# A change to a kernel

A Trainium2 kernel in Tile. Each change is traced through the code before it is run; then its result is given, and at the end why.

## The inputs

From the reference program:

~~~python
D_MODEL = 1024
BATCH = 1
SEQ = 256
DEPTH = 1
CHUNK = 64
Q_BLOCK = 128
EPS = 1e-6
DA_HEADS = 8
DA_HEAD_DIM = 64
DA_WIDTH = DA_HEADS * 2 * DA_HEAD_DIM
ROPE_THETA = 10000.0
ML_HEADS = 4
ML_WIDTH = D_MODEL
ML_HEAD_DIM = ML_WIDTH // ML_HEADS
CONV_WIDTH = 4
D_FF = 2816
FFN_RES = 0.5
N_MOD = 9
DEPTH_2 = 2
N_A_LAYERS = DEPTH_2 // 2
N_B_LAYERS = DEPTH_2 - N_A_LAYERS
A_HEADS = 8
A_HEAD_DIM = 128
A_WIDTH = A_HEADS * A_HEAD_DIM
A_CONV = 4
A_CHUNK = 64
B_HEADS = 16
B_GROUPS = 2
B_HPG = B_HEADS // B_GROUPS
B_HEAD_DIM = 64
B_WIDTH = B_HEADS * B_HEAD_DIM
N_BRANCH = 3
L_CMP = 32
CMP_STRIDE = 16
CMP_HIDDEN = 256
L_SLC = 64
N_SEL = 16
WINDOW = 512
Q_BLOCK_2 = 64
NUM_BUCKETS = 32
MAX_DISTANCE = 128
NEG_INF = -1e30
SEL_BOOST = 1e9
_drawn_inputs = setup_inputs
def setup_inputs(seed=0):
    out = dict(first_inputs(seed))
    for name, value in second_inputs(seed + 1).items():
        if name != "x":
            out[name + "_2"] = value
    return out
def setup_inputs(seed=0):
    import zlib
    import numpy as np
    out = dict(_drawn_inputs(seed))
    spreads = {}
    factors = {'lambda_q1': 8.0,
     'lambda_q2': 2.896,
     'g_subln': 4.116,
     'conv_b': 7.572,
     'ml_skip': 7.213,
     'g_mlnorm': 6.043,
     'g_ff2': 2.91,
     'rel_bias_2': 5.956,
     'ada_b_2': 3.386,
     'norm_g_2': 8.0,
     'a_onorm_g_2': 8.0,
     'kv_norm_g_2': 8.0,
     'cmp_pos_k_2': 8.0,
     'cmp_pos_v_2': 8.0,
     'cmp_k_w1_2': 4.665,
     'cmp_k_w2_2': 4.783,
     'final_g_2': 2.9}
    for name, (base, spread) in spreads.items():
        noise = np.random.default_rng([zlib.crc32(name.encode()), seed]).standard_normal(out[name].shape)
        drawn = base * np.exp(spread * noise) if base else spread * noise
        out[name] = __import__('jax').numpy.asarray(drawn.astype(out[name].dtype))
    for name, factor in factors.items():
        out[name] = (out[name] * factor).astype(out[name].dtype)
    return out
~~~

## The kernel

This version passes the check below. Parts that the changes do not touch are left out, as marked.

~~~python
import math
from contextlib import ExitStack, contextmanager, nullcontext
import numpy as np
import concourse.bass as bass
import concourse.tile as tile
from concourse import mybir
from concourse._compat import with_exitstack
F32 = mybir.dt.float32
F32R = mybir.dt.float32r
AF = mybir.ActivationFunctionType
OP = mybir.AluOpType
AX = mybir.AxisListType.X
P = 128
T = 256
D = 1024
KD = D // P
FF = 2816
KF = FF // P
NEG = -1e30
# ... lines 20 to 22 left out
def _stream(w):
    w = np.asarray(w)
    k, n = w.shape[0] // P, w.shape[1] // P
    if k == KD:
        t = w.reshape(k, P, n // 2, 2, P).transpose(2, 0, 3, 1, 4)
    else:
        t = w.reshape(k, P, n, P).transpose(2, 0, 1, 3)
    t = t.reshape(n * k, P, P)
    return np.ascontiguousarray(t.reshape(-1, 16, P, P).transpose(0, 2, 1, 3).reshape(-1, P, 16 * P))
def _wide(w, nc_, kc):
    w = np.asarray(w)
    k, n = w.shape[0] // P, w.shape[1]
    t = w.reshape(k // kc, kc, P, n // nc_, nc_).transpose(3, 0, 2, 1, 4)
    return np.ascontiguousarray(t.reshape(-1, P, kc * nc_))
# ... lines 37 to 48 left out
def _pad(v, at=0):
# ... lines 50 to 52 left out
def _constants():
# ... lines 54 to 58 left out
    cos, sin = np.cos(ang).astype(np.float32), np.sin(ang).astype(np.float32)
    c["cos"] = np.tile(cos, (4, 1))
# ... lines 61 to 65 left out
        same = (i[:, None] // (2 * b) == i[None, :] // (2 * b))
# ... lines 67 to 69 left out
    c["id16"] = np.tile(np.eye(16).reshape(1, 256), (P, 1))
    c["sel8"] = i[:, None] % 32 == np.arange(8)[None, :]
# ... lines 72 to 74 left out
    c["cok"] = ok.T.reshape(2, P, 16).transpose(1, 0, 2).reshape(P, 32)
    c["cneg"] = np.where(c["cok"] > 0, 0.0, NEG)
    c["bd"] = 0.5 * (i[:, None] // 16 == np.arange(8)[None, :])
    c["gsel"] = np.concatenate([i[:, None] % 32 == 4 + np.arange(32)[None, :], i[:, None] % 32 == np.arange(4)[None, :]],
# ... lines 79 to 85 stand in the diff
    nf = np.maximum(n, 1).astype(np.float32)
    large = 16 + (np.log(nf / np.float32(16)) / np.float32(math.log(8.0)) * np.float32(16)).astype(np.int32)
    return np.where(n < 16, n, np.minimum(large, 31))
def _bias_constants():
    d = 255 - np.arange(384)
    hot = (_bucket(d)[None, :] == np.arange(32)[:, None]) & (d >= 0)
    neg = np.where(d < 0, -NEG, 0.0)
    dc = np.arange(T)[None, :] - (16 * np.arange(15)[:, None] + 31)
    hc = (_bucket(dc)[None] == np.arange(32)[:, None, None]) & (dc >= 0)
    hcp = np.zeros((4, 32, 4, T), np.float32)
    for j in range(15):
# ... lines 97 to 103 stand in the diff
for _n, _w in CST_SPEC:
    CST[_n] = (_o, _w)
    _o += _w
NCST = _o
ADA_ORDER = [2, 4, 3, 5, 7, 6, 8, 10, 9, 11, 13, 12, 14]
def pack(inp):
    g = {k: np.asarray(v) for k, v in inp.items()}
    a = {}
    a["xT"] = np.ascontiguousarray(g["x"][0].T.reshape(KD, P, T).transpose(1, 0, 2))
    def col(*ws):
        return np.concatenate(ws, 1)
    for s in "12":
        wg = g[f"w{s}_gate"][0].reshape(D, KF, P)
        wu = g[f"w{s}_up"][0].reshape(D, KF, P)
# ... lines 118 to 130 left out
    wif = g["w_if"][0].reshape(3 * KD, P, 8)
# ... lines 132 to 141 left out
    a["wba"] = np.ascontiguousarray(ba.reshape(KD, P, P).transpose(1, 0, 2).reshape(1, P, KD * P))
    q, k, v = (aw[:, 1024 * i:1024 * i + 1024].reshape(D, 8, P) for i in range(3))
# ... lines 144 to 147 left out
    a["wqkv"] = _stream(np.concatenate(order, 1))
    a["wz"] = _stream(aw[:, 3072:4096])
    a["wao"] = _stream(g["a_out_w_2"][0])
    kv = g["kv_w_2"].reshape(D, 6, 2, 64)
    a["wkvk"] = _stream(np.concatenate([kv[:, 0].reshape(D, P), kv[:, 1].reshape(D, P), kv[:, 2, 0], kv[:, 4, 0],
                                        kv[:, 2, 1], kv[:, 4, 1]], 1))
# ... lines 154 to 160 stand in the diff
        a["cw1" + n] = np.ascontiguousarray(g[f"cmp_{n}_w1_2"].reshape(2, 8, P, 256).transpose(0, 2, 1, 3)
                                            .reshape(2, P, 2048))
    a["cw2"] = np.ascontiguousarray(np.stack([g["cmp_k_w2_2"], g["cmp_v_w2_2"]]).reshape(2, 2, P, 64)
                                    .transpose(2, 0, 1, 3))
# ... lines 165 to 167 left out
    a["rel"] = rel.reshape(P, 64)
    a["wada"] = np.ascontiguousarray(g["w_ada"][0].T.reshape(72, P, D))
    a["wada2"] = np.ascontiguousarray(g["ada_w_2"].transpose(0, 2, 1).reshape(48, P, D))
    a["cs"] = np.ascontiguousarray(np.concatenate([g["c"], g["c_2"]], 0))
# ... lines 172 to 191 left out
def tile_kernel(ctx: ExitStack, tc: tile.TileContext, a, stages=ALL, dbg=None):
# ... lines 193 to 195 left out
    wp = ctx.enter_context(tc.tile_pool(name="weights", bufs=2))
# ... lines 197 to 201 left out
    def big(sp, name, dt=F32, n=KD, w=T, tag=None):
        return sp.tile([P, n, w], dt, name=name, tag=tag or name)
# ... lines 204 to 207 left out
    def bank(name, ring, shape=(P, 512)):
        i = turn[ring] = turn.get(ring, -1) + 1
        b = rings[ring][i % len(rings[ring])]
        return pp.tile(list(shape), F32, name=name, tag=f"b{b}", bufs=1)
    def mmbank(name="mm", tag="mm"):
        return bank(name, tag, (P, 2, T))
    def pbank(name, tag, bufs, shape=(P, 512)):
        return bank(name, tag, shape)
# ... lines 216 to 222 left out
    last = {}
# ... lines 224 to 228 left out
    def C(n):
        o, w = CST[n]
        t, o0 = next((t_, l_) for l_, r_, t_ in reversed(held) if l_ <= o < r_)
        return t[:, o - o0:o - o0 + w]
# ... lines 233 to 252 left out
    RAW = 5
# ... lines 254 to 260 left out
    def ada_row():
        t = ap.tile([P, D], F32, name="crow")
        src = a["cs"][len(csrc):len(csrc) + 1]
        nc.sync.dma_start(t, bass.AP(tensor=src.tensor, offset=src.offset, ap=[[0, P], [1, D]]))
        csrc.append(t)
    def first_row():
        nc.scalar.activation(epsc, epsc, AF.Silu)
        nc.vector.memset(epsc, EPS)
        c1 = wp.tile([1, D], F32, name="c1", tag="raw", bufs=RAW)
# ... lines 270 to 272 left out
        ps = [bank("pc1", "ot") for _ in range(2)]
# ... lines 274 to 303 left out
        bias = lambda k, w: V("ada_b_2", i // 8 * 8 - 72 + k, w) if l else V("b_ada", i // 8 * 8 + k, w)
# ... lines 305 to 342 left out
    def wblock(src, half=None, behind=()):
# ... lines 344 to 367 left out
        last["PE"] = nc.tensor.matmul(out, wl[:, o:o + P], xh[k], start=False, stop=stop, skip_group_check=True)
    def gemm(src, nblk, x, consumer, kt=KD, tag="mm", order=None, alone=None):
        if kt == KD:
            order = order or list(range(KD))
            for b in range(nblk):
                wb = wblock(src[b])
                if alone and b == nblk - 1:
                    for n in range(2):
                        ps = mmbank(tag=tag)
                        for k in order:
                            mm3(ps[:, 0], wb[k // 4], (2 * (k % 4) + n) * P, x, k, k == order[0], k == order[-1])
                        alone(2 * b + n, ps[:, 0])
                    return
                ps = mmbank(tag=tag)
                for k in order:
                    for n in range(2):
                        mm3(ps[:, n], wb[k // 4], (2 * (k % 4) + n) * P, x, k, k == order[0] and n == 0, k == order[-1])
                consumer(2 * b, ps)
            return
        ps = None
        blk = None
        for t in range(nblk * 16):
            if t % 16 == 0:
                blk = wblock(src[t // 16])
            n, k = divmod(t, kt)
            by_one = alone and n >= nblk * 16 // kt - 2
            if k == 0 and (n % 2 == 0 or by_one):
                ps = mmbank()
            mm3(ps[:, 0 if by_one else n % 2], blk[t % 16 // 8], t % 8 * P, x, k, k == 0, k == kt - 1)
            if k == kt - 1 and by_one:
                alone(n, ps[:, 0])
            elif k == kt - 1 and n % 2 == 1:
                consumer(n - 1, ps)
    def gemm_x(src, nblk, x, consumer):
        xh, xl = x
        for j in range(nblk // 2):
            ps = [mmbank().rearrange("p a b -> p (a b)") for _ in range(2)]
            for b in range(2):
                for hf, (wh, wl) in enumerate(wblock(src[2 * j + b])):
                    for kk in range(2):
                        k = 4 * b + 2 * hf + kk
                        for i, (x_, w_) in enumerate(((xh, wh), (xh, wl), (xl, wh))):
                            for t in range(2):
                                nc.tensor.matmul(ps[t], x_[k][:, t * P:(t + 1) * P], w_[:, kk * 512:(kk + 1) * 512],
                                                 start=(k == 0 and i == 0), stop=(k == KD - 1 and i == 2),
                                                 skip_group_check=True)
            for t in range(2):
                consumer(j, t, ps[t])
# ... lines 416 to 421 left out
    def bcast_cols(ps, r, idx, dst0=0):
        for j, c_ in enumerate(idx):
# ... lines 424 to 444 left out
        ps = pbank("pss", "ss", 1)
# ... lines 446 to 448 left out
    def open_norm(weights=None, ring="ss"):
# ... lines 450 to 466 left out
        def close(ready=None):
            ps = pbank("pss", ring, 1)
            cols = [(n * t + j, t, j) for j in reversed(range(n)) for t in range(2)]
            for x, lastly in ((acc, False), ([acc[n]] * n, True)):
                for o, t, j in cols:
                    nc.tensor.matmul(ps[:, o:o + 1], x[j][:, t * P:(t + 1) * P],
                                     weights(KD - 1) if lastly and j else ones[:, 0:1],
                                     start=not lastly and o == cols[0][0], stop=lastly and o == cols[-1][0],
                                     skip_group_check=True)
# ... lines 476 to 483 left out
    def norm_parts(hh, rb, A, S, name="u", pool=None):
# ... lines 485 to 519 left out
    def after(*engines):
        with ExitStack() as st_:
            for e in engines:
                if e in last:
                    st_.enter_context(tc.issue_after(last[e].ins))
            yield
# ... lines 526 to 528 left out
    def ffn(st, gu, dn, A, S, G, extra=None, head=None, weights=None, silu=None):
        ada_rate[0] = 1.0 if head is not None else 1.4
        sp = st.enter_context(tc.tile_pool(name="ffn", bufs=1))
        rb, _ = rms() if head is None else first_norm(sp, silu)
# ... lines 533 to 577 left out
        gemm(dn, 11, (ghk, glk), kt=KF, **resid(G))
    def mix(st):
        sp = st.enter_context(tc.tile_pool(name="mix", bufs=1))
        wk = st.enter_context(tc.tile_pool(name="mixw", bufs=1))
        rb, _ = rms()
        u = norm_u(h, rb, lambda k: dv("A2", k), lambda k: mod(3, k))
        constants(sp, "cos", "mneg")
        with after("u7D", "u7A"):
# ... lines 586 to 589 left out
            lc = sp.tile([P, 8], F32, name="lc")
            for j in range(2):
                nc.vector.scalar_tensor_tensor(lt, lam4[:, 2 * j], 1.0, lam4[:, 2 * j + 1], op0=OP.mult, op1=OP.mult,
                                               accum_out=lc[:, j:j + 1])
# ... lines 594 to 602 stand in the diff
        nc.sync.dma_start(wif, a["wif"])
        xmh = big(sp, "xmh", F32R)
        xml = big(sp, "xml", F32R)
# ... lines 606 to 608 left out
        def cons_xm(n, ps):
            s2 = slice(n, n + 2)
            nc.scalar.copy(xmh[:, s2], ps)
            nc.vector.tensor_sub(xml[:, s2], ps, xmh[:, s2].bitcast(F32))
            for j in range(2):
                i = n + j
                cv = small("cv", pool=wk, bufs=3, tag="t1")
                nc.scalar.activation(cv, ps[:, j], AF.Identity, bias=V("conv_b", i), scale=V("conv_w", 24 + i))
# ... lines 617 to 622 left out
        qr = [sp.tile([P, T], F32, name=f"qr{i}", tag=f"ya{i}") for i in range(8)]
        kr = [sp.tile([P, T], F32, name=f"kr{i}", tag=f"yb{i}") for i in range(8)]
        def cons_rope(n, ps, dst, scale):
            raw = wk.tile([P, 2, T], F32, name="rraw", bufs=4, tag="t2a")
            nc.scalar.activation(raw, ps, AF.Copy, scale=scale)
            sw = wk.tile([P, 2, T], F32, name="rsw", bufs=3, tag="t2b")
            for b in range(4):
                o = 32 * (b ^ 1)
                nc.scalar.dma_start(sw[32 * b:32 * b + 32], raw[o:o + 32])
            nc.vector.tensor_mul(raw, raw, C("cos")[:, None, :].to_broadcast([P, 2, T]))
            nc.vector.tensor_mul(sw, sw, C("sin")[:, None, :].to_broadcast([P, 2, T]))
            for j in range(2):
                nc.vector.tensor_add(dst[n + j], raw[:, j], sw[:, j])
        ada_rate[0] = 0.2
# ... lines 637 to 643 stand in the diff
        ml = {}
        for typ, nm, tag in ((2, "v", "xm"), (0, "q", "xmh"), (1, "k", "xml")):
            x_ = (tiles(xmh), tiles(xml)) if nm == "v" else (tiles(xch), tiles(xcl))
# ... lines 647 to 649 left out
            for hd in range(4):
                ps = mmbank()
                for k in range(2):
                    for n in range(2):
                        mm3(ps[:, n], w[hd // 2], (hd % 2 * 4 + k * 2 + n) * P, x_, 2 * hd + k, k == 0 and n == 0,
                            k == 1)
                nc.scalar.copy(d_[:, 2 * hd:2 * hd + 2], ps)
        gpp = pbank("gpp", "sc", 2)
# ... lines 658 to 665 left out
        nc.tensor.matmul(gpr[:36, :T], C("gsel"), gpart, start=True, stop=True)
# ... lines 667 to 671 left out
        nc.scalar.activation(r2, r2, AF.Exp, scale=-1.0)
        nc.scalar.activation(r2, r2, AF.Ln, bias=1.0)
# ... lines 674 to 678 left out
        nc.scalar.activation(r2, r2, AF.Exp, scale=-1.0)
# ... lines 680 to 690 left out
        for hd in range(4):
# ... lines 692 to 704 left out
        for hd in range(4):
            pb = pbank("mpb", "ot", 2)
            nc.tensor.matmul(pb[:, :T], C("ident")[0:4, hd:hd + 1].to_broadcast([4, P]), r0, start=True, stop=True)
            w = small("mw", w=384, pool=wk, bufs=4, tag="t2a")
            nc.vector.scalar_tensor_tensor(w[:, 0:T], pb[:, 0:T], mcol[:, hd:hd + 1], C("mneg"), op0=OP.add,
                                           op1=OP.min)
            nc.vector.scalar_tensor_tensor(w[:, T:], pb[:, P:T], mcol[:, 4 + hd:5 + hd], C("mneg")[:, :P], op0=OP.add,
                                           op1=OP.min)
            nc.scalar.activation(w, w, AF.Exp)
            qk = pbank("mqk", "sc", 2)
# ... lines 715 to 731 left out
        for hd in range(4):
            w = ws[hd]
            num = pbank("mnum", "sc", 2, (P, 2, T))
            for e in range(2):
                c0 = hd * T + e * P
                nc.tensor.matmul(num[:, e], vt[:, 0, c0:c0 + P], w[:, 0:T], start=True, stop=False,
                                 skip_group_check=True)
                nc.tensor.matmul(num[:, e, P:], vt[:, 1, c0:c0 + P], w[:, T:], start=False, stop=True,
                                 skip_group_check=True)
            nc.scalar.copy(hcell[:, 2 * hd:2 * hd + 2], num)
# ... lines 742 to 744 left out
            for t in range(2):
                colsum(12 + 4 * t + hd, sq[:, t * P:(t + 1) * P])
        nc.vector.scalar_tensor_tensor(dr, stat[:, 12:20], 1.0 / T, de, op0=OP.mult, op1=OP.add)
# ... lines 748 to 787 stand in the diff
            nc.tensor.matmul(po[:, P:T], va[:, 1, hd * P:(hd + 1) * P], at[:, T:], start=False, stop=True,
                             skip_group_check=True)
            o = sp.tile([P, T], F32, name=f"o32_{hd}", tag=f"ya{hd}")
            nc.scalar.copy(o, po[:, :T])
            sq = small("dsq", pool=wk, bufs=3, tag="t1")
# ... lines 793 to 795 left out
            o32.append(o)
# ... lines 797 to 799 left out
        def gate(d_, i, b):
            gemm(a["wgo"][4 * i + b:4 * i + b + 1], 1, u,
# ... lines 802 to 819 left out
        for hd in range(8):
# ... lines 821 to 825 left out
        for b in range(4):
# ... lines 827 to 832 left out
            for hd in (2 * b, 2 * b + 1):
# ... lines 834 to 837 left out
                yh = sp.tile([P, T], F32R, name=f"yah{hd}", tag=f"yb{hd}")
# ... lines 839 to 865 left out
    def delta(st, fin):
        sp = st.enter_context(tc.tile_pool(name="delta", bufs=1))
        wk = st.enter_context(tc.tile_pool(name="deltaw", bufs=1))
        dp = st.enter_context(tc.tile_pool(name="deltad", bufs=1, space=bass.MemoryType.DRAM))
        NB = 2
        constants(sp, "mneg", "sel8")
        ident = C("ident")
# ... lines 873 to 875 left out
        else:
            rb, _ = rms()
# ... lines 878 to 882 left out
        def cons_qkv(n, ps):
            hd = n // 2
            if hd < 8:
                src = (hd, 8 + hd)
                dst = [q8[:, hd], k8[:, hd]]
            else:
                src = (n, n + 1)
# ... lines 890 to 898 left out
            th = wk.tile([P, 2, T], F32, name="th", bufs=2)
# ... lines 900 to 912 left out
        ps = mmbank()
# ... lines 914 to 982 left out
        def prep(hd):
            q_, k_ = q8[:, hd], k8[:, hd]
# ... lines 985 to 988 left out
            X = wk.tile([P, T], F32, name="X", bufs=2)
# ... lines 990 to 1001 left out
            m_ = sp.tile([P, 2, 2, P], F32, name=f"MA{hd}")
# ... lines 1003 to 1064 left out
        zs = big(sp, "zs")
# ... lines 1066 to 1069 left out
        TU = [wk.tile([P, 2, 2, P], F32, name=f"TU{i}") for i in range(8)]
        for g in range(2):
            hs = range(4 * g, 4 * g + 4)
            if g == 1:
# ... lines 1074 to 1083 left out
                gemm(a["wz"][3:4], 1, u, lambda n, ps: nc.scalar.copy(zs[:, 6 + n:8 + n], ps), tag="ot")
            for hd in hs:
                for c_ in range(2):
                    nc.vector.tensor_mul(TU[hd][:, c_].rearrange("p t (a b) -> p t a b", a=8),
                                         TC[:, :, 8 * g + 4 * c_ + hd % 4, None, :].to_broadcast([P, 2, 8, 16]),
                                         bd16[:, None].to_broadcast([P, 2, 8, 16]))
            for lev in (16, 32):
                for hd in hs:
                    tu = TU[hd]
                    pP = pbank("pP", "sc", 2, (P, 2, P))
                    for c_ in range(2):
# ... lines 1095 to 1105 stand in the diff
                pP = pbank("pP", "sc", 2, (P, 2, 64))
                for c_ in range(2):
                    nc.tensor.matmul(pP[hi, c_], MA[hd][lo, c_, 0, hi], tu[lo, c_, 0, lo], start=True, stop=True)
                Pm = wk.tile([P, 2, P], F32, name="Pm", bufs=NB)
                nc.scalar.copy(Pm[hi, :, lo], pP[hi])
                pT = pbank("pT", "ot", 2, (P, 2, 64))
                for c_ in range(2):
                    nc.tensor.matmul(pT[lo, c_], Pm[hi, c_, lo], tu[hi, c_, 1, hi], start=True, stop=True)
                nc.scalar.activation(tu[lo, :, 1, hi], pT[lo], AF.Copy, scale=-1.0)
        vn2 = sp.tile([P, 2, 8, P], F32, name="vn2", tag="q8")
        S1 = [wk.tile([P, 4, P], F32, name="S1", tag="cv", bufs=2) for _ in range(2)]
        def step(left, right, put):
            for g in range(2):
                pn = pbank("pn", "sc", 2, (P, 4, P))
# ... lines 1120 to 1136 left out
        for hd in range(8):
# ... lines 1138 to 1154 left out
        yh, yl = [], []
        for hd in range(8):
# ... lines 1157 to 1169 left out
    dq = ctx.enter_context(tc.tile_pool(name="bias", bufs=1, space=bass.MemoryType.DRAM))
    dTB = dq.tile([16, 16, 384], F32, name="dTB")
    dCB = dq.tile([P, 512], F32, name="dCB")
    def biases(sp):
# ... lines 1174 to 1201 left out
        nc.vector.tensor_scalar(gw[:, 8:16], gw[:, 8:16], EPS, None, op0=OP.add)
# ... lines 1203 to 1205 left out
    def nsa(st):
        sp = st.enter_context(tc.tile_pool(name="nsa", bufs=1))
        wk = st.enter_context(tc.tile_pool(name="nsaw", bufs=1))
        ident = C("ident")
        constants(sp, "cok", "sel30")
        rb, _ = rms([("sq",), ("rmsA", "rmsD"), ("s3A", "s3D"), ("s7A", "s7D")])
        su = norm_u(h, rb, lambda k: V("kv_norm_g_2", k), None, name="s", pool=sp)
        u = norm_u(h, rb, lambda k: dv("A5", k), lambda k: mod(12, k))
# ... lines 1214 to 1220 stand in the diff
                nc.scalar.copy(tmp, ps)
                for g in range(2):
# ... lines 1223 to 1229 stand in the diff
        for hf, (wh, wl) in enumerate(wblock(a["wkvv"][0])):
            for kc in range(4):
                k = 4 * hf + kc
                for i, (x_, w_) in enumerate(((su[0], wh), (su[0], wl), (su[1], wh))):
                    for t in range(2):
                        nc.tensor.matmul(pv[t][:, 0], x_[k][:, t * P:(t + 1) * P], w_[:, kc * T:(kc + 1) * T],
                                         start=(k == 0 and i == 0), stop=(k == KD - 1 and i == 2),
# ... lines 1237 to 1250 stand in the diff
        VB = [sp.tile([P, 8, 64], F32, name=f"VB{g}") for g in range(2)]
# ... lines 1252 to 1258 stand in the diff
                src = bass.AP(tensor=base.tensor, offset=base.offset, ap=[list(base.ap[0]), [2, 16], [16, 15]])
                nc.vector.tensor_add(bl[:, :, 15 * g:15 * g + 15], src,
                                     V("pos_" + "kv"[typ], 0, 16)[:, :, None].to_broadcast([P, 16, 15]))
            bls.append(bl)
        hids = []
        phb = {}
        def compress(typ, half):
            if not half:
                phb[typ] = bank("ph", "ot", (P, T))
            ph = phb[typ]
            for b in (2 * half, 2 * half + 1):
                raw = wp.tile([P, 8 * P], F32, name="raw", tag="raw", bufs=RAW)
                nc.sync.dma_start(raw, a["cw1" + "kv"[typ]][b // 2][:, b % 2 * 8 * P:(b % 2 + 1) * 8 * P])
                for j in range(4):
                    nc.tensor.matmul(ph[32 * j:32 * j + 32], bls[typ][:, 4 * b + j], raw[:, j * T:(j + 1) * T],
# ... lines 1274 to 1280 stand in the diff
                nc.tensor.matmul(pt[:, ht], phs[:, ht * P:(ht + 1) * P], C("sel30"), start=True, stop=True)
            hid = wk.tile([P, 2, 30], F32, name="chid", bufs=2)
            nc.scalar.activation(hid, pt, AF.Tanh, scale=0.5)
            nc.vector.scalar_tensor_tensor(hid, hid, 1.0, pt, op0=OP.add, op1=OP.mult)
            hids.append(hid)
        def expand(typ):
            hid = hids[typ]
            if typ == 0:
                p2 = bank("p2", "sc")
                for o in (0, 64):
                    for ht in range(2):
                        nc.tensor.matmul(p2[o:o + 64, :30], cw2[:, 0, ht], hid[:, ht], start=(ht == 0), stop=(ht == 1))
                    nc.scalar.activation(kc[o:o + 64, :, o // 64, :15],
# ... lines 1294 to 1301 left out
            for g in range(2):
# ... lines 1303 to 1306 left out
                nc.vector.tensor_mul(VB[g], p2[:, None, :64].to_broadcast([P, 8, 64]),
                                     C("bd")[:, :, None].to_broadcast([P, 8, 64]))
        def queries(b):
            gemm(a["wbq"][b:b + 1], 1, u, lambda n, ps: cons_q(2 * b, ps))
        gcol = sp.tile([P, 2, 48], F32, name="gcol")
        rawg = wk.tile([P, KD * 48], F32, name="rawg", tag="w2", bufs=3)
# ... lines 1313 to 1315 left out
        nc.scalar.copy(gh.rearrange("p a b -> p (a b)"), rawg)
        nc.vector.tensor_sub(gl.rearrange("p a b -> p (a b)"), rawg, gh.bitcast(F32).rearrange("p a b -> p (a b)"))
        def gates():
            pg = bank("pg", "sc")
            for k in range(KD):
# ... lines 1321 to 1342 stand in the diff
            if i == 2:
                expand(0)
        gates()
        expand(1)
        nc.scalar.dma_start(CB.rearrange("p a b c -> p (a b c)"), dCB)
        d2a = dTB[0, 0, 0:1]
# ... lines 1349 to 1361 stand in the diff
            nc.vector.tensor_reduce(cs[:, 0], L, AX, OP.max)
            nc.vector.tensor_sub(L, L, b3(cs[:, 0], 16))
            nc.scalar.activation(L, L, AF.Exp)
            nc.vector.tensor_mul(L, L, C("cok")[:, None, 16 * t:16 * t + 16].to_broadcast([P, 16, 16]))
            nc.vector.tensor_reduce(cs[:, 1], L, AX, OP.add)
            nc.vector.tensor_scalar(cs[:, 1], cs[:, 1], 1e-30, None, op0=OP.max)
            nc.vector.reciprocal(cs[:, 2], cs[:, 1])
# ... lines 1369 to 1407 stand in the diff
                pw[b] = mmbank()
            w = wblock(a["wbo"][b], half)[0]
            for k in range(4 * half, 4 * half + 4):
                for n in range(2):
# ... lines 1412 to 1470 stand in the diff
        show("x3", h)
        rb, _ = rms()
        for k in range(KD):
# ... lines 1474 to 1481 left out
    nc.vector.scalar_tensor_tensor(gb, V("b_ada", 8, 8), 1.0, V("g_ff1", 0, 8), op0=OP.add, op1=OP.mult)
    constants(cp, "ident", "ident")
# ... lines 1484 to 1527 left out
~~~

## The check

Each version is built for the chip and then run in the instruction-level simulator with its race detector on. The run must end, and the outputs must be finite and agree with the reference within bounds. A version can fail by a data race, a semaphore race, a deadlock, NaN or inf, wrong values, a read of memory that it has not written, or a refusal by the build. The simulator fills memory that was never written with NaN and refuses most reads of bytes that still belong to an earlier tile. Tile gives a tile its slot at its first write; tiles of one tag take their slots in the order in which the code first writes them, while other ready work may be reordered; a deadlock over slots is found when the kernel is built. The race detector takes semaphore waits and drains, with what follows from them, as order. Queue order serves between TensorE's matmuls and transposes, except in the row-tile case below; on another engine it does not order a compute instruction's write after an earlier compute instruction's read, whatever the distance. It also counts as data races, when nothing orders them, two engines on one PSUM bank and 32-partition quadrant, reads included; two matmuls from different row tiles of one tiling mode into one bank and quadrant; and two Pool instructions in which different Q7 cores both read or both write the same 16 partitions, the cores being counted from each operand's start partition. A wait on an engine's compute instruction covers its earlier compute instructions. Most reads of SBUF or PSUM bytes last written under another tensor's name are refused, padding included.

## Change 1, to the kernel above

~~~diff
--- before.py
+++ after.py
@@ -79,7 +79,7 @@
                                1) & (i[:, None] % 32 < 8)
     c["gsel"][:, 4:32] = False
     c["sel30"] = i[:, None] % 32 == np.arange(30)[None, :]
-    c["cmb"] = np.concatenate([np.eye(64), np.eye(64)], 0)
+    c["dneg"] = np.where((i[:, None] < 64) & (np.arange(T)[None, :] >= 192), -NEG, 0.0)
     return c
 def _bucket(dist):
     n = np.maximum(dist, 0)
@@ -97,7 +97,7 @@
         hcp[j % 4, :, j // 4] = hc[:, j]
     return (hot.astype(np.float32), np.tile(neg[None], (16, 1)).astype(np.float32),
             hcp.reshape(P, 4 * T), dc)
-CST_SPEC = [("ident", P), ("cos", T), ("sin", T), ("cmb", 64), ("gsel", 36), ("mneg", T), ("lo16", P), ("lo32", P),
+CST_SPEC = [("ident", P), ("cos", T), ("sin", T), ("dneg", T), ("gsel", 36), ("mneg", T), ("lo16", P), ("lo32", P),
             ("bd16", P), ("id16", 256), ("sel8", 8), ("cok", 32), ("cneg", 32), ("bd", 8), ("sel30", 30)]
 CST = {}
 _o = 0
@@ -154,7 +154,8 @@
     a["wkvv"] = _wide(np.concatenate([kv[:, 3].reshape(D, P), kv[:, 5].reshape(D, P)], 1), 256, 8)
     bw = g["b_in_w_2"][0]
     a["wbq"] = _stream(bw[:, :1024])
-    a["wbz"] = _wide(bw[:, 1024:4096], 512, 4)
+    z = bw[:, 1024:4096].reshape(D, 3, 8, P)
+    a["wbz"] = _stream(np.concatenate([z[:, 0], z[:, 1:].transpose(0, 2, 1, 3).reshape(D, 16, P)], 1).reshape(D, -1))
     a["wbg"] = _wide(bw[:, 4096:], 48, 8)
     a["wbo"] = _stream(g["b_out_w_2"][0])
     for n in "kv":
@@ -594,9 +595,6 @@
             nc.scalar.activation(lc[:, 2:4], lc[:, 0:2], AF.Exp)
             nc.vector.tensor_sub(lc[:, 4:5], lc[:, 3:4], lc[:, 2:3])
             nc.vector.tensor_scalar(lc[:, 5:6], lc[:, 4:5], -(0.8 - 0.6 * math.exp(0.0)), None, op0=OP.add)
-            nc.vector.memset(lc[0:64, 5:6], 1.0)
-            cmb = sp.tile([P, 64], F32, name="cmbl")
-            nc.vector.tensor_scalar(cmb, C("cmb"), lc[:, 5:6], None, op0=OP.mult)
             gsub = sp.tile([P, 1], F32, name="gsub")
             nc.vector.tensor_scalar(gsub, V("g_subln"), 1.0 - (0.8 - 0.6 * math.exp(0.0)), None, op0=OP.mult)
         wif = sp.tile([P, 24, 32], F32, name="wif")
@@ -637,7 +635,7 @@
         rings["mm"] = [0, 1, 2, 4, 5, 6, 7]
         for b in range(4):
             gemm(a["wxm"][b:b + 1], 1, u, lambda n, ps: cons_xm(2 * b, ps))
-            gemm(a["wqa"][b:b + 1], 1, u, lambda n, ps: cons_rope(2 * b, ps, qr, 0.125))
+            gemm(a["wqa"][b:b + 1], 1, u, lambda n, ps: cons_rope(2 * b, ps, qr, -0.125))
             gemm(a["wka"][b:b + 1], 1, u, lambda n, ps: cons_rope(2 * b, ps, kr, 1.0))
         ada_rate[0] = 1.5
         rings["mm"] = [0, 1, 2]
@@ -748,40 +746,35 @@
         nc.scalar.activation(dr, dr, AF.Sqrt)
         rm = sp.tile([P, 8], F32, name="rm")
         nc.vector.reciprocal(rm, dr)
-        E2 = sp.tile([P, 2, 4, T], F32, name="E2", tag="wif")
-        E = [E2[:, 0], E2[:, 1]]
-        for e in E:
-            nc.vector.memset(e[:, 0, 64:P], 0.0)
-            nc.vector.memset(e[:, 2, 192:T], 0.0)
+        E2 = sp.tile([P, 2, 2, 384], F32, name="E2", tag="wif")
         o32 = []
         def attend(hd):
-            e = E[hd % 2]
+            e = E2[:, hd % 2]
             st_ = small("dst", w=12, pool=wk)
-            for c0, c1 in ((0, 3), (1, 2)):
+            for m in range(2):
                 ps = pbank("dsc", "sc", 2)
-                off = {c0: 0, c1: 64 * (c0 + 1)}
-                for c_ in (c0, c1):
-                    ext = 64 * (c_ + 1)
-                    for m in range(2):
-                        r = slice(64 * m, 64 * m + 64)
-                        nc.tensor.matmul(ps[r, off[c_]:off[c_] + ext], qr[hd][r, 64 * c_:64 * c_ + 64],
-                                         kr[hd][r, :ext], start=True, stop=True)
-                for c_ in (c0, c1):
-                    ext = 64 * (c_ + 1)
-                    nc.vector.tensor_reduce(st_[:, c_:c_ + 1], ps[:, off[c_]:off[c_] + ext], AX, OP.max, negate=True)
-                    nc.scalar.activation(e[:, c_, :ext], ps[:, off[c_]:off[c_] + ext], AF.Exp,
-                                         bias=st_[:, c_:c_ + 1], accum_out=st_[:, 4 + c_:5 + c_])
-            nc.vector.reciprocal(st_[:, 8:12], st_[:, 4:8])
-            cm = wk.tile([P, 4, 64], F32, name="cm", bufs=3, tag="t1")
-            nc.vector.tensor_mul(cm, cmb[:, None, :].to_broadcast([P, 4, 64]),
-                                 st_[:, 8:12][:, :, None].to_broadcast([P, 4, 64]))
+                r = slice(64 * m, 64 * m + 64)
+                for i, (t, o, ext) in enumerate(((0, 0, P), (1, P, T))):
+                    nc.tensor.matmul(ps[:, o:o + ext], qr[hd][r, t * P:(t + 1) * P], kr[hd][r, :ext], start=True, stop=True)
+                for i, (t, o, ext) in enumerate(((0, 0, P), (1, P, T))):
+                    j = 2 * i + m
+                    x_ = e[:, m, o:o + ext]
+                    nc.vector.tensor_tensor_reduce(x_, ps[:, o:o + ext], C("dneg")[:, T - ext:], 1.0, -NEG,
+                                                   OP.add, OP.min, st_[:, j:j + 1])
+                    nc.scalar.activation(x_, x_, AF.Exp, bias=st_[:, j:j + 1], scale=-1.0,
+                                         accum_out=st_[:, 4 + j:5 + j])
+            c_ = st_[:, 8:12]
+            nc.vector.reciprocal(c_, st_[:, 4:8])
+            for i, x_ in enumerate((slice(0, P), slice(P, 384))):
+                nc.vector.tensor_scalar(e[:, 1, x_], e[:, 1, x_], c_[:, 2 * i + 1:2 * i + 2], lc[:, 5:6], op0=OP.mult,
+                                        op1=OP.mult)
+                nc.vector.scalar_tensor_tensor(e[:, 0, x_], e[:, 0, x_], c_[:, 2 * i:2 * i + 1], e[:, 1, x_],
+                                               op0=OP.mult, op1=OP.add)
             pt = pbank("dpt", "ot", 2)
-            for c_ in range(4):
-                nc.tensor.matmul(pt[:, 64 * c_:64 * c_ + 64], e[:, c_, 0:P], cm[:, c_], start=True, stop=True)
-            for c_ in (2, 3):
-                nc.tensor.matmul(pt[:, P + 64 * c_:P + 64 * c_ + 64], e[:, c_, P:], cm[:, c_], start=True, stop=True)
+            for j in range(3):
+                nc.tensor.transpose(pt[:, j * P:(j + 1) * P], e[:, 0, j * P:(j + 1) * P], C("ident"))
             at = small("dat", w=384, pool=wk, bufs=3, tag="t2b")
-            nc.vector.tensor_copy(at, pt[:, :384])
+            nc.scalar.copy(at, pt[:, :384])
             po = pbank("dpo", "ot", 2)
             nc.tensor.matmul(po[:, :T], va[:, 0, hd * P:(hd + 1) * P], at[:, :T], start=True, stop=False,
                              skip_group_check=True)
@@ -1095,11 +1088,15 @@
                         nc.tensor.matmul(pP[:, c_], MA[hd][:, c_, 0], tu[:, c_, 0], start=True, stop=True)
                     Pm = wk.tile([P, 2, P], F32, name="Pm", bufs=NB)
                     nc.vector.tensor_mul(Pm, pP, C(f"lo{lev}")[:, None, :].to_broadcast([P, 2, P]))
-                    pT = pbank("pT", "ot", 2, (P, 2, 2, P))
+                    pT = pbank("pT", "ot", 2, (P, 2, P))
                     for c_ in range(2):
-                        nc.tensor.matmul(pT[:, c_, 0], tu[:, c_, 1], Pm[:, c_], start=True, stop=True)
-                        nc.tensor.matmul(pT[:, c_, 1], Pm[:, c_], tu[:, c_, 1], start=True, stop=True)
-                    last["tu"] = nc.vector.tensor_sub(tu, tu, pT)
+                        nc.tensor.matmul(pT[:, c_], tu[:, c_, 1], Pm[:, c_], start=True, stop=True)
+                    last["tu"] = nc.vector.tensor_sub(tu[:, :, 0], tu[:, :, 0], pT)
+                    if lev == 16:
+                        nc.vector.transpose(tu[:, :, 1], tu[:, :, 0])
+                    else:
+                        for o in (0, 64):
+                            nc.vector.transpose(tu[o:o + 32, :, 1, o + 32:o + 64], tu[o + 32:o + 64, :, 0, o:o + 32])
             lo, hi = slice(0, 64), slice(64, P)
             for hd in hs:
                 tu = TU[hd]
@@ -1214,7 +1211,8 @@
         CB = sp.tile([P, 2, 16, 16], F32, name="CB")
         TB = sp.tile([P, 16, T], F32, name="TB")
         XK = sp.tile([P, 2, 2, T], F32, name="XK", tag="Y")
-        kk = sp.tile([P, 2, T], F32, name="kk")
+        KH = sp.tile([P, 2, 2, T], F32R, name="KH")
+        KL = sp.tile([P, 2, 2, T], F32R, name="KL")
         def cons_kv(n, ps):
             if n == 0:
                 tmp = wk.tile([P, 2, T], F32, name="ktmp", tag="w2", bufs=3)
@@ -1223,7 +1221,14 @@
                     nc.scalar.dma_start(XK[0:64, :, g], tmp[64 * g:64 * g + 64])
                     nc.scalar.dma_start(XK[64:P, :, g, :T - 1], tmp[64 * g:64 * g + 64, :, 1:])
             else:
-                nc.scalar.copy(kk, ps)
+                for br in range(2):
+                    src = ps[64 * br:64 * br + 64]
+                    own = KH[64 * br:64 * br + 64, :, br]
+                    oth = slice(64 - 64 * br, P - 64 * br)
+                    nc.scalar.copy(own, src)
+                    nc.scalar.copy(KH[oth, :, br], own.bitcast(F32))
+                    nc.vector.tensor_sub(KL[64 * br:64 * br + 64, :, br], src, own.bitcast(F32))
+                    nc.vector.tensor_sub(KL[oth, :, br], src, own.bitcast(F32))
         gemm(a["wkvk"], 2, su, cons_kv)
         vtok = sp.tile([P, 2, T], F32, name="vtok")
         pv = [mmbank() for _ in range(2)]
@@ -1237,14 +1242,15 @@
                                          skip_group_check=True)
         for t in range(2):
             nc.scalar.copy(vtok[:, t], pv[t][:, 0])
-        Q = sp.tile([P, 16, T], F32, name="Q")
-        Qn = [sp.tile([P, 4, T], F32, name=f"Qn{i}", tag=f"z{1 + i}") for i in range(2)]
+        Q = sp.tile([P, 16, T], F32R, name="Q")
+        Qn = sp.tile([P, 8, T], F32, name="Qn")
         def cons_q(n, ps):
-            nc.scalar.activation(Qn[n // 4][:, n % 4:n % 4 + 2], ps, AF.Copy, scale=-0.125)
-            for hh in range(2):
-                for o in range(2):
-                    nc.scalar.activation(Q[64 * o:64 * o + 64, 2 * n + hh:2 * n + hh + 3:2], ps[64 * hh:64 * hh + 64],
-                                         AF.Copy, scale=-0.125)
+            nc.scalar.activation(Qn[:, n:n + 2], ps, AF.Copy, scale=-0.125)
+            for o in range(2):
+                r, l = slice(64 * o, 64 * o + 64), slice(64 - 64 * o, P - 64 * o)
+                hs = slice(2 * n + o, 2 * n + o + 3, 2)
+                nc.scalar.copy(Q[r, hs], Qn[r, n:n + 2])
+                nc.vector.tensor_sub(Q[l, hs], Qn[r, n:n + 2], Q[r, hs].bitcast(F32))
         cw2 = sp.tile([P, 2, 2, 64], F32, name="cw2")
         nc.sync.dma_start(cw2, a["cw2"])
         kc = sp.tile([P, 2, 2, 16], F32, name="kc")
@@ -1252,7 +1258,7 @@
         nc.vector.memset(kc, 0.0)
         bls = []
         for typ in range(2):
-            bl = wk.tile([P, 16, 32], F32, name="blk", bufs=2)
+            bl = wk.tile([P, 16, 32], F32, name="blk", tag="nL1", bufs=3)
             nc.gpsimd.memset(bl[:, :, 30:], 0.0)
             for g in range(2):
                 base = XK[:, typ, g]
@@ -1274,7 +1280,7 @@
                                      start=(b == 0), stop=(b == 3), skip_group_check=True)
             if not half:
                 return
-            phs = wk.tile([P, T], F32, name="phs", bufs=2)
+            phs = wk.tile([P, T], F32, name="phs", tag="nL0", bufs=3)
             nc.scalar.copy(phs, ph)
             pt = bank("pht", "ot", (P, 2, 30))
             for ht in range(2):
@@ -1321,22 +1327,20 @@
                 for i, (x_, w_) in enumerate(((u[0], gh), (u[0], gl), (u[1], gh))):
                     nc.tensor.matmul(pg[:48, :T], w_[:, k], x_[k], start=(k == 0 and i == 0),
                                      stop=(k == KD - 1 and i == 2), skip_group_check=True)
-            grow = wk.tile([48, T], F32, name="grow")
+            grow = wk.tile([48, T], F32, name="grow", tag="nL0", bufs=3)
             nc.scalar.activation(grow, pg[:48, :T], AF.Tanh, scale=0.5)
             pt = bank("pgt", "sc", (P, 2, 48))
             for t in range(2):
                 nc.tensor.transpose(pt[:, t], grow[:, t * P:(t + 1) * P], ident[0:48, 0:48])
             nc.vector.tensor_scalar(gcol, pt, 0.25, 0.25, op0=OP.mult, op1=OP.add)
-        zs = {}
-        def zpart(br, g):
-            z_ = sp.tile([P, 2, 512], F32, name=f"zs{br}{g}", tag=f"z{(br + 3 * g) % 4}")
-            zs[br, g] = z_
-            def put(j, t, ps):
-                th = wk.tile([P, 512], F32, name="zth", tag="w2", bufs=3)
+        def zpair(b):
+            z_ = wk.tile([P, 2, T], F32, name="zs", bufs=3)
+            def put(n, ps):
+                th = wk.tile([P, 2, T], F32, name="zth", tag="w2", bufs=3)
                 nc.scalar.activation(th, ps, AF.Tanh, scale=0.5)
-                nc.vector.scalar_tensor_tensor(z_[:, t], th, 1.0, ps, op0=OP.add, op1=OP.mult)
-            b = 4 * br + 2 * g
-            gemm_x(a["wbz"][b:b + 2], 2, u, put)
+                nc.vector.scalar_tensor_tensor(z_, th, 1.0, ps, op0=OP.add, op1=OP.mult)
+            gemm(a["wbz"][b:b + 1], 1, u, put)
+            return z_
         for i in range(4):
             queries(i)
             compress(i // 2, i % 2)
@@ -1349,13 +1353,13 @@
         for i in range(8):
             nc.scalar.dma_start(TB[16 * i:16 * i + 16], bass.AP(tensor=d2a.tensor, offset=d2a.offset + 127 - 16 * i,
                                                                 ap=[[383, 16], [16 * 384, 16], [1, T]]))
-        Y = sp.tile([P, 2, 2, 512], F32, name="Y")
+        Y = sp.tile([P, 8, T], F32, name="Y")
         b3 = lambda x, n: x[:, :, None].to_broadcast([P, x.shape[1], n])
         Ls = []
         for t in range(2):
             pc = bank("pcs", "sc", (P, 16, 16))
             for i in range(8):
-                nc.tensor.matmul(pc[:, 2 * i:2 * i + 2], Qn[i // 4][:, i % 4, t * P:(t + 1) * P], kc[:, i // 4], start=True, stop=True)
+                nc.tensor.matmul(pc[:, 2 * i:2 * i + 2], Qn[:, i, t * P:(t + 1) * P], kc[:, i // 4], start=True, stop=True)
             L = wk.tile([P, 16, 16], F32, name="cL", bufs=2)
             cs = wk.tile([P, 4, 16], F32, name="cs", bufs=2)
             nc.vector.tensor_sub(L, CB[:, t], pc)
@@ -1369,39 +1373,29 @@
             nc.vector.tensor_mul(cs[:, 3], cs[:, 2], gcol[:, t, 0:16])
             nc.vector.tensor_mul(L, L, b3(cs[:, 3], 16))
             Ls.append(L)
-        zpart(0, 0)
-        EcT = []
+        z0 = [zpair(0)]
+        EcT = wk.tile([P, 2, T], F32, name="EcT")
         for t in range(2):
             pt = bank("pct", "sc")
             for g in range(2):
                 nc.tensor.transpose(pt[:, g * P:(g + 1) * P], Ls[t][:, 8 * g:8 * g + 8].rearrange("p a b -> p (a b)"),
                                     ident)
-            e = wk.tile([P, 2, P], F32, name="EcT", bufs=2)
-            nc.scalar.copy(e, pt[:, :T].rearrange("p (a b) -> p a b", a=2))
-            EcT.append(e)
-        zpart(0, 1)
-        for g in range(2):
-            for t in range(2):
-                pc = bank("poc", "ot")
-                nc.tensor.matmul(pc, EcT[t][:, g], VB[g].rearrange("p a b -> p (a b)"), start=True, stop=True)
-                nc.vector.tensor_mul(Y[:, t, g], pc, zs[0, g][:, t])
-        zpart(1, 0)
+            nc.scalar.copy(EcT[:, :, t * P:(t + 1) * P], pt[:, :T].rearrange("p (a b) -> p a b", a=2))
+        for b in range(4):
+            if b:
+                z0.append(zpair(b))
+            pc = bank("poc", "ot", (P, 2, T))
+            for i in range(2):
+                p = 2 * b + i
+                nc.tensor.matmul(pc[:, i], VB[p // 4][:, 2 * (p % 4):2 * (p % 4) + 2].rearrange("p a b -> p (a b)"),
+                                 EcT[:, p // 4], start=True, stop=True)
+            nc.vector.tensor_mul(Y[:, 2 * b:2 * b + 2], pc, z0[b])
         rings["mm"] = [0, 1]
         rings["qk"] = [2, 3]
         rings["pt"] = [4, 5]
         rings["av"] = [6, 7]
-        mn = sp.tile([P, 4, 2, 8], F32, name="mn")
-        co = sp.tile([P, 4, 2, 8], F32, name="co")
         yh = big(sp, "nyh", F32R, tag="sh")
         yl = big(sp, "nyl", F32R, tag="sl")
-        def features(g):
-            for n in (4 * g, 4 * g + 2):
-                pt = bank("nyt", "pt", (P, 2, T))
-                for j in range(2):
-                    for t in range(2):
-                        nc.tensor.transpose(pt[:, j, t * P:(t + 1) * P], Y[:, t, g, (n - 4 * g + j) * P:(n - 4 * g + j + 1) * P], ident)
-                nc.scalar.copy(yh[:, n:n + 2], pt)
-                nc.vector.tensor_sub(yl[:, n:n + 2], pt, yh[:, n:n + 2].bitcast(F32))
         pw = {}
         def outputs(b, half):
             if half == 0:
@@ -1412,59 +1406,61 @@
                     mm3(pw[b][:, n], w, (2 * (k % 4) + n) * P, (tiles(yh), tiles(yl)), k, k == 0 and n == 0, k == KD - 1)
             if half:
                 resid(lambda k: mod(14, k))["consumer"](2 * b, pw[b])
-        for p_, (g, br) in enumerate(((0, 0), (0, 1), (1, 0), (1, 1))):
-            r = slice(64 * br, 64 * br + 64)
-            vc = slice(P * br + 64 * g, P * br + 64 * g + 64)
-            O = [bank("av", "av", (P, 8, 64)) for _ in range(2)]
-            for i in range(8):
-                hd = 8 * g + i
-                ps = bank("qk", "qk", (P, 384))
-                L = wk.tile([P, 384], F32, name="nL", bufs=3)
-                for t, o, ext in ((1, 0, T), (0, T, P)):
-                    q_ = nc.tensor.matmul(ps[:, o:o + ext], Q[r, hd, t * P:(t + 1) * P], kk[r, g, :ext], start=True,
-                                          stop=True)
-                    if i == 0:
-                        last["qk"] = q_
-                for t, o, ext in ((1, 0, T), (0, T, P)):
-                    m_ = mn[:, p_, t, i:i + 1]
-                    nc.vector.tensor_tensor_reduce(L[:, o:o + ext], ps[:, o:o + ext], TB[:, hd, T - ext:], 1.0, -NEG,
-                                                   OP.add, OP.min, m_)
-                    nc.scalar.activation(L[:, o:o + ext], L[:, o:o + ext], AF.Exp, bias=m_, scale=-1.0,
-                                         accum_out=co[:, p_, t, i:i + 1])
+        def maps(hd):
+            g = hd // 8
+            ps = [bank("qk", "qk", (P, 2, n)) for n in (T, P)]
+            for p_, t, ext in ((0, 1, T), (1, 0, P)):
+                for j, k_ in enumerate((KH, KL)):
+                    last["qk"] = nc.tensor.matmul(ps[p_], Q[:, hd, t * P:(t + 1) * P], k_[:, g, :, :ext], start=j == 0,
+                                                  stop=j == 1)
+            L1 = wk.tile([P, 2, T], F32, name="nL1", bufs=3)
+            L0 = wk.tile([P, 2, P], F32, name="nL0", bufs=3)
+            st_ = wk.tile([P, 12], F32, name="nst", bufs=4)
+            for p_, L, ext in ((0, L1, T), (1, L0, P)):
+                for br in range(2):
+                    i = 2 * p_ + br
+                    m_ = st_[:, i:i + 1]
+                    nc.vector.tensor_tensor_reduce(L[:, br], ps[p_][:, br], TB[:, hd, T - ext:], 1.0, -NEG, OP.add, OP.min, m_)
+                    nc.scalar.activation(L[:, br], L[:, br], AF.Exp, bias=m_, scale=-1.0, accum_out=st_[:, 4 + i:5 + i])
+            c_ = st_[:, 8:12]
+            nc.vector.tensor_scalar(c_, st_[:, 4:8], 1e-30, None, op0=OP.max)
+            nc.vector.reciprocal(c_, c_)
+            for p_, L in ((0, L1), (1, L0)):
+                for br in range(2):
+                    gate = gcol[:, 1 - p_, 16 + 16 * br + hd:17 + 16 * br + hd]
+                    nc.vector.tensor_scalar(L[:, br], L[:, br], c_[:, 2 * p_ + br:2 * p_ + br + 1], gate, op0=OP.mult, op1=OP.mult)
+            out = []
+            for br in range(2):
                 pt = bank("pt", "pt", (P, 384))
-                for j in range(3):
-                    nc.tensor.transpose(pt[:, j * P:(j + 1) * P], L[:, j * P:(j + 1) * P], ident)
-                ET = wk.tile([P, 384], F32, name="nET", bufs=3)
-                if i % 2:
-                    nc.scalar.copy(ET, pt)
-                else:
-                    nc.vector.tensor_copy(ET, pt)
-                nc.tensor.matmul(O[1][:, i], ET[:, 0:P], vtok[:, 0, vc], start=True, stop=False, skip_group_check=True)
-                nc.tensor.matmul(O[1][:, i], ET[:, P:T], vtok[:, 1, vc], start=False, stop=True, skip_group_check=True)
-                nc.tensor.matmul(O[0][:, i], ET[:, T:], vtok[:, 0, vc], start=True, stop=True)
-            c_ = co[:, p_]
-            nc.vector.tensor_scalar(c_, c_, 1e-30, None, op0=OP.max)
-            nc.vector.reciprocal(c_, c_)
-            o = 16 + 16 * br + 8 * g
-            nc.vector.tensor_mul(c_, c_, gcol[:, :, o:o + 8])
-            for t in range(2):
-                y = wk.tile([P, 8, 64], F32, name="ny", tag="w2", bufs=3)
-                nc.vector.tensor_mul(y, O[t], b3(c_[:, t], 64))
-                yf = y.rearrange("p a b -> p (a b)")
-                nc.vector.tensor_mul(yf, yf, zs[1 + br, g][:, t])
-                nc.vector.tensor_add(Y[:, t, g], Y[:, t, g], yf)
-            with after("qk"):
-                if p_ < 3:
-                    zpart(*((2, 0), (1, 1), (2, 1))[p_])
-                if p_ == 1:
-                    features(0)
-                if p_ == 3:
-                    outputs(0, 0)
-                    outputs(1, 0)
+                for j, src in enumerate((L0[:, br], L1[:, br, :P], L1[:, br, P:])):
+                    nc.tensor.transpose(pt[:, j * P:(j + 1) * P], src, ident)
+                ET = wk.tile([P, 384], F32, name="nET", bufs=5)
+                nc.scalar.copy(ET, pt)
+                out.append(ET)
+            return out
+        for p in range(8):
+            g = p // 4
+            z_ = zpair(4 + p)
+            ET = [maps(2 * p + i) for i in range(2)]
+            av = bank("av", "av", (P, 2, T))
+            for br in range(2):
+                vc = slice(P * br + 64 * g, P * br + 64 * g + 64)
+                for kt in range(2):
+                    for i in range(2):
+                        nc.tensor.matmul(av[64 * i:64 * i + 64, br, P * kt:], vtok[:, kt, vc],
+                                         ET[i][br][:, T * kt:T + P * kt], start=kt == 0, stop=kt == 1, skip_group_check=True)
+            y = wk.tile([P, 2, T], F32, name="ny", tag="w2", bufs=3)
+            nc.vector.tensor_mul(y, av, z_)
+            nc.vector.tensor_add(y[:, 0], y[:, 0], y[:, 1])
+            nc.vector.tensor_add(Y[:, p], Y[:, p], y[:, 0])
+            nc.scalar.copy(yh[:, p], Y[:, p])
+            nc.vector.tensor_sub(yl[:, p], Y[:, p], yh[:, p].bitcast(F32))
+        with after("qk"):
+            outputs(0, 0)
+            outputs(1, 0)
         rings["mm"] = [2, 3]
         outputs(2, 0)
         outputs(3, 0)
-        features(1)
         open_norm(ring="av")
         for b in range(4):
             outputs(b, 1)
~~~

### Trace

1. Hunks in order.
 - `cmb` becomes `dneg` (width 64 to 256) in `CST_SPEC`.
 - `wbz` is packed by `_stream`.
 - `mix` loses `cmbl` and the memset of `lc`, and `qr` is negated.
 - `attend` is rewritten: `E2` [P,2,2,384], banks `sc` and `ot`.
 - `delta`: half of `pT` is replaced by `nc.vector.transpose`.
 - `nsa` keys: `kk` becomes `KH`/`KL`. `Q` becomes F32R and `Qn` one tile.
 - `blk`, `phs`, `grow` move to tags `nL1` and `nL0`.
 - `zpart` becomes `zpair`, and `Y` becomes feature-major.
 - The branch loop becomes `maps` plus a loop over 8 head pairs. `features` goes.

2. `dneg`: is it resident in `attend`? `constants(sp, "cos", "mneg")` covers the run cos, sin, dneg, gsel, mneg, so `C("dneg")` resolves there. For ext=128 the slice `[:, T - ext:]` is columns 128..255, so rows below 64 are masked at local keys 64..127. For ext=256 they are masked at keys 192..255. That is the 64-token chunk mask the old `ext = 64 * (c_ + 1)` gave.

3. `attend` signs. `qr` carries -0.125, so `ps` is the negated score. Adding 1e30 and taking `OP.min` gives -max, and `scale=-1.0, bias=st_` gives exp(score - max). Masked entries give exp(about -1e30) = 0. Every column of `e[:, m]` is written (0..127 and 128..383), so the removed memsets leave no unwritten bytes.

4. `lc[:, 5:6]` is read on all 128 partitions. The printed writers are `lc[:, j:j + 1]`, `lc[:, 2:4]`, `lc[:, 4:5]` and `lc[:, 5:6]`, all full height. Its value is minus lambda. The second map is scaled by `c_[2i+1]` and that; the first by `c_[2i]`, then added. j = 2i+m puts sums in 4..7 and reciprocals in 8..11. It matches.

5. Row tiles in `attend`: m=0 contracts partitions 0..63, m=1 64..127. Do both write one bank? Each m calls `pbank("dsc", "sc", 2)`, so each has its own tile. When the ring returns to a bank, the new matmul waits for the `tensor_tensor_reduce` that read the old tile, and that read waited for the old matmuls. Ordered. The second `start=True` in a bank clears bits, not data, as the Trainium skill states under PSUM, and the first group is already closed.

6. Transposes: j=0 is t0/keys 0..127, j=1 is t1/keys 0..127, j=2 is t1/keys 128..255. The retained product uses `at[:, :T]` with `va[:, 0]` and `at[:, T:]` into `po[:, P:T]`. It matches. `E2` is 6144 B on tag `wif`, down from 8192.

7. `delta`: the Trainium skill says the VectorE transpose works in separate 32×32 blocks (VectorE page). Does that break the level step? At `lev == 16` the matrix starts block-diagonal in 16s through `bd16`, and `lo16` keeps the update inside 32-blocks. All off-diagonal 32-blocks are zero, so blockwise transpose equals the full one. At 32 the only new blocks are rows o+32..o+63, columns o..o+31, for o = 0 and 64. They go to rows o..o+31, columns o+32..o+63 of copy 1. Direction check: the later 64-step fills `Pm[hi, :, lo]` and `tu[lo, :, 1, hi]`, so copy 0 is lower and copy 1 upper. Consistent. There is one SBUF input per transpose, so the two-quadrant hazard does not arise. Each operand has partitions and innermost run divisible by 32, and the middle c_ dim only repeats blocks. The dependence on `tensor_sub` is in the same tile, tracked by Tile.

8. `wbz`: z is (D,3,8,128). Branch 0's 8 tiles come first, then pairs (br1 p, br2 p). That is 24 tiles, or 12 blocks of [128, 2048], and `zpair(b)` for b = 0..11 indexes them. Block 4+p gives `z_[:, 0]` = branch 1 pair p and `z_[:, 1]` = branch 2. Right.

9. `KH`/`KL`: `wkvk` tile 2+g holds branch 0 in rows 0..63 and branch 1 in 64..127. `own` is [64, 2, T] over g. For br=0 own is rows 0..63 and oth 64..127; for br=1 swapped. All four half-by-branch areas of both tiles are written. The subtraction reads `ps` and `own` at the same start partition, with only one PSUM input. Could ACT and DVE meet on the bank? Each subtraction waits for the ACT copy of its own quadrants, and ACT's next PSUM read is in the other two quadrants. Tile also serializes same-bank pairs of two engines within one tile. Closed.

10. `Q`: n=0, o=0 gives heads 0 and 2; n=6, o=1 gives `slice(13, 16, 2)`, heads 13 and 15. The high part sits in rows r and the low part in rows l. Contracting K=128 with duplicated `KH`, then `KL`, gives (Qh+Ql)·(Kh+Kl). Both operands are F32R; N is 512 or 256, one bank each, start/stop over j. No row tiling remains there.

11. `maps`: p_=0 is t=1. `gcol[:, 1 - p_, ...]` selects t, and the column 16+16·br+hd agrees with the old 16+16·br+8g+i. `st_` indices 2p_+br agree across minimum, sum and reciprocal. `ET` holds t0/k0, t1/k0, t1/k1. In the product kt=0 takes columns 0..255 and kt=1 takes 256..383 into `av[..., 128:]`. Correct.

12. Accumulation bits in `av`: i=0 and i=1 write partitions 0..63 and 64..127. A start on i=1 clears only quadrants 2 and 3, so the open group of i=0 survives to kt=1. For br=1 the start clears the bank's bits after br=0 has closed. These are column tiles with the full K=128, so the different-row-tile collision does not apply.

13. Slots. `zs` has 3 buffers but `z0` lists four tiles: `zpair(3)` needs the slot of `z0[0]`, whose last reader, the b=0 multiply, precedes it in code. No cycle. `nET` has 5 and holds 4 live per pair; the sixth write needs the first tile, freed by `av` matmuls that depend only on the first four. `nL1` holds two `blk` (2048 B each, both consumed by `compress`), then `L1`. `nL0` takes `phs` twice, `grow`, then `L0`. All reads cover written bytes: `bl` is written in 0..14, 15..29 and 30..31.

14. Compressed branch: `EcT[:, g, token]` has rows (head, block). `VB` slices of two heads give 128 features, and p=7 uses `VB[1]` heads 6 and 7. `pc` is filled for both i before the multiply. `Y` shares its slot with `XK`, whose readers finish with `bl`.

15. Outputs: `outputs(0,0)` and `(1,0)` take banks 0 and 1; then `[2, 3]` serve the other two, and `open_norm(ring="av")` uses 6 and 7. In the code, `yh` and `yl` are written for all 8 tiles before any reader.

16. Space in `nsa`, per partition. Gone: kk 2048, z tags 16384, mn/co 512, grow 1024, phs 2048, blk 4096, EcT 2048, nL 4608, nET 4608; 37376 in all. New: KH/KL 8192, Qn 8192, zs 6144, EcT 2048, nL1 6144, nL0 3072, nET 7680, nst about 192 to 512; up to 41984. Growth is about 4.5 KiB. The total cannot be formed because other pools are left out, so a refusal is neither shown nor excluded.

17. Weighing. No printed line leads to a fault. The riskiest new access is the blockwise transpose in `delta`, closed by the `lo16` and `lo32` structure and the explicit o+32 slices. Space in `nsa` and the 3-D transpose operands remain as residual build risks. The forecast is a pass.

Verdict before the run: it passes the check (chance of passing: 80 in 100).

### Result

The version passed the check.

## Why change 1 passed

A near version failed with a data race:

~~~text
PsumBankConflict: PSUM bank conflict (core 0): PE WRITE(dsc_4055) and the earlier PE WRITE(dsc_4055) both use PSUM bank 6, partitions 0-31, and nothing orders them: the earlier instruction is PE instruction #2510 and engine PE is only synchronized with PE instructions through #2497. PSUM collision: two Tensor Engine matmuls from different row tiles (stationary operands at SBUF partitions 0 and 64, tiling mode 64x128) write the same PSUM bank quadrant (partitions 0-127 and 0-127) without ordering. The PE array runs different row tiles of one tiling mode concurrently; on trn2 this is NRT error 1004 (PSUM_COLLISION) at 4 or more fp32 columns per matmul and silently wrong sums at 1-2 columns.
[cut]
~~~

From that version to this one (the hunks that bear on the fault; one other is left out):

~~~diff
--- before.py
+++ after.py
@@ -752,14 +752,13 @@
             e = E2[:, hd % 2]
             st_ = small("dst", w=12, pool=wk)
-            for i, (t, o, ext) in enumerate(((0, 0, P), (1, P, T))):
+            for m in range(2):
                 ps = pbank("dsc", "sc", 2)
-                for m in range(2):
-                    r = slice(64 * m, 64 * m + 64)
-                    nc.tensor.matmul(ps[:, m * ext:(m + 1) * ext], qr[hd][r, t * P:(t + 1) * P], kr[hd][r, :ext],
-                                     start=True, stop=True)
-                for m in range(2):
+                r = slice(64 * m, 64 * m + 64)
+                for i, (t, o, ext) in enumerate(((0, 0, P), (1, P, T))):
+                    nc.tensor.matmul(ps[:, o:o + ext], qr[hd][r, t * P:(t + 1) * P], kr[hd][r, :ext], start=True, stop=True)
+                for i, (t, o, ext) in enumerate(((0, 0, P), (1, P, T))):
                     j = 2 * i + m
                     x_ = e[:, m, o:o + ext]
-                    nc.vector.tensor_tensor_reduce(x_, ps[:, m * ext:(m + 1) * ext], C("dneg")[:, T - ext:], 1.0, -NEG,
+                    nc.vector.tensor_tensor_reduce(x_, ps[:, o:o + ext], C("dneg")[:, T - ext:], 1.0, -NEG,
                                                    OP.add, OP.min, st_[:, j:j + 1])
                     nc.scalar.activation(x_, x_, AF.Exp, bias=st_[:, j:j + 1], scale=-1.0,
~~~

The easiest place to break was the pair of score products in `attend`. Map m contracts `qr[hd][r, ...]` with `r = slice(64 * m, 64 * m + 64)`, so m=0 and m=1 run on different row tiles, and each now writes all 128 output partitions.

The near version took one `pbank("dsc", "sc", 2)` per token tile and put both maps in it, at `ps[:, m * ext:(m + 1) * ext]`. The message names that: two PE writes to `dsc_4055` in bank 6, stationary operands at partitions 0 and 64, mode 64x128, both on partitions 0-127. Disjoint columns did not help.

This version makes `for m in range(2):` the outer loop and calls `pbank` inside it. A `dsc` tile receives two products of one row tile; another map can reuse the bank only after the `tensor_tensor_reduce` reads of the old tile.

The older kernel also used both row tiles in one bank, but wrote `ps[r, ...]`, so the two maps met in no common quadrant.

The rule stands in the message and on the Trainium skill's PSUM page, which agree: queue order does not separate different row tiles of one tiling mode in one bank and quadrant. The page gives error 1004 for this on trn2. This version on a chip: not run.

The trace in hindsight. The forecast was right. Step 5 decided it: it asked whether row tiles 0..63 and 64..127 share a bank and closed on a separate `pbank` call per m, with reuse ordered through the reads.

Recounted: `E2` 6144 B against 8192 B; in `nsa` 37376 B gone and up to 41984 B new, up to 4608 B of growth; `nET` four live of five.

The pass settles step 16's open space question and step 17's doubt over the transpose operands. Step 7's block argument leaned on `lo16` and `lo32`, whose definitions are left out.

To carry over. When a rewrite moves 64-row matmuls from separate output partitions to full-height outputs, check that products whose stationary operands start at partitions 0 and 64 never share a PSUM bank and quadrant without a wait or an explicit drain between them; disjoint columns are not enough.
